# A change to a kernel

A Trainium2 kernel in Tile for eight cores. Each change is traced through the code before it is run; then its result is given, and at the end why.

## The inputs

From the reference program:

~~~python
D_MODEL = 1024
BATCH = 1
SEQ = 2048
DEPTH = 1
CHUNK = 64
N_META = 16
META_PAD = CHUNK - N_META
GDN_HEADS = 8
GDN_DK = 128
GDN_DV = 128
GDN_CONV = 4
GDN_QK_W = GDN_HEADS * GDN_DK
GDN_V_W = GDN_HEADS * GDN_DV
SWA_HEADS = 16
SWA_KV_HEADS = 4
SWA_GROUPS = SWA_HEADS // SWA_KV_HEADS
SWA_HD = 64
SWA_Q_W = SWA_HEADS * SWA_HD
SWA_KV_W = SWA_KV_HEADS * SWA_HD
WINDOW = 128
WINDOW_CHUNKS = WINDOW // CHUNK
N_BRANCH = 2
IN_WIDTHS = (GDN_QK_W, GDN_QK_W, GDN_V_W, GDN_V_W, GDN_HEADS, GDN_HEADS,
             SWA_Q_W, SWA_KV_W, SWA_KV_W, SWA_Q_W, D_MODEL, D_MODEL)
IN_VALUE_SEGMENTS = (2, 8)
DEEPNORM_ALPHA = (2.0 * DEPTH) ** 0.25
DEEPNORM_BETA = (8.0 * DEPTH) ** -0.25
LN_EPS = 1e-5
RMS_EPS = 1e-6
L2_EPS = 1e-6
kernel_name = "hybrid_gdn_swa_sink_alibi_metatoken_deepnorm"
~~~

The reference program's inputs, by name, type and shape, before any split over the cores:

~~~text
x: bfloat16 [1, 2048, 1024]
meta_tokens: bfloat16 [16, 1024]
w_in: bfloat16 [1, 1024, 8720]
b_gate: bfloat16 [1, 2048]
conv_w: bfloat16 [1, 4, 3072]
a_log: bfloat16 [1, 8]
dt_bias: bfloat16 [1, 8]
gdn_norm_w: bfloat16 [1, 128]
sinks: bfloat16 [1, 16]
w_proj_a: bfloat16 [1, 1024, 1024]
w_proj_b: bfloat16 [1, 1024, 1024]
w_out: bfloat16 [1, 1024, 1024]
ln_w: bfloat16 [1, 1024]
ln_b: bfloat16 [1, 1024]
~~~

## The kernel

This version passes the check below.

~~~python
import collections
import numpy as np
import ml_dtypes
import concourse.bass as bass
import concourse.tile as tile
from concourse import mybir
from concourse.kernels.custom_comms.mesh import tile_mesh_allgather_device, tile_mesh_alltoall_device
F32 = mybir.dt.float32
BF16 = mybir.dt.bfloat16
ACTF = mybir.ActivationFunctionType
ALU = mybir.AluOpType
AX = mybir.AxisListType
BF = ml_dtypes.bfloat16
GROUPS = [list(range(8))]
LP = 2176
UNITS = 17
NEG = -1.0e30
ALPHA = 2.0 ** 0.25
QSCALE_LN = -0.5 * float(np.log(128.0))
LEVELS = (1, 2, 4, 8, 16, 32, 64)
HALF = ((0, 9), (9, 8))
def input_shard_spec():
    return {}
def _tables():
    j = np.arange(128)[:, None]
    i = np.arange(128)[None, :]
    t = {}
    t["ident"] = np.eye(128, dtype=np.float32).astype(BF)
    lm = np.zeros((128, 7, 128), np.float32)
    for n, s in enumerate(LEVELS):
        lm[:, n] = -1.0 * ((j // (2 * s) == i // (2 * s)) & ((j // s) % 2 == 0) & ((i // s) % 2 == 1))
    t["lmask"] = lm.astype(BF)
    t["cmask"] = np.where(i >= j, 0.0, NEG).astype(np.float32).astype(BF)
    tri = np.zeros((128, 2, 128), np.float32)
    tri[:, 0] = j <= i
    tri[:, 1] = 1.0
    t["tri"] = tri
    for n, (_, nu) in enumerate(HALF):
        w = 2 * nu
        sel = np.zeros((3 * w, w), np.float32)
        for m in range(3):
            sel[m * w + np.arange(w), np.arange(w)] = 1.0
        t["sel%d" % n] = sel.astype(BF)
    slopes = np.exp2(-8.0 * np.arange(1, 17) / 16.0)
    qi = np.arange(64)[:, None]
    band = np.zeros((8, 128, 192), np.float32)
    meta = np.zeros((8, 128, 72), np.float32)
    for h in range(16):
        rows = slice(64 * (h % 2), 64 * (h % 2) + 64)
        band[h // 2, rows] = -8.0 * slopes[h] * np.abs(128 + qi - np.arange(192)[None, :])
        for c in range(4):
            meta[h // 2, rows, 16 * c:16 * c + 16] = -8.0 * slopes[h] * (16 + 64 * c + qi - np.arange(16)[None, :])
        meta[h // 2, rows, 64:72] = -8.0 * slopes[h] * 256.0 * np.arange(8)[None, :]
    t["band"] = band
    t["metab"] = meta
    return t
def kernel(tc, ins, outs):
    nc = tc.nc
    T = {k: nc.inline_tensor(v, name="tb_" + k) for k, v in _tables().items()}
    x = ins["x"]
    w_in = ins["w_in"][0, :, :].rearrange("(ko p) n -> p ko n", p=128)
    V, S, G, PE = nc.vector, nc.scalar, nc.gpsimd, nc.tensor
    pid = nc.sync.partition_id()
    pidv = nc.vector.partition_id()
    pidg = nc.gpsimd.partition_id()
    with (
        tc.sbuf_pool(name="const", bufs=1) as cp,
        tc.sbuf_pool(name="main", bufs=1) as mp,
        tc.sbuf_pool(name="wts", bufs=2) as wp,
        tc.sbuf_pool(name="rot", bufs=2) as rp,
        tc.psum_pool(name="psA", bufs=2) as psA,
        tc.psum_pool(name="psB", bufs=3) as psB,
        tc.psum_pool(name="psC", bufs=1) as psC,
        tc.psum_pool(name="psD", bufs=2) as psD,
    ):
        def bank(dtype=F32, n=512):
            return psB.tile([128, n], dtype, tag="g", name="gbank")
        def cload(name, shape, src, dt=F32, eng=None):
            tl = cp.tile(shape, dt, tag=name, name=name)
            (eng or nc.gpsimd).dma_start(tl[:], src)
            return tl
        xT = mp.tile([128, 8, LP], BF16, name="xT", tag="xT")
        wo_ = mp.tile([128, 8, 912], BF16, name="wown", tag="wown")
        WQ, WK, WV, WZ, WQB, WKK, WZB, WVB = 0, 128, 256, 384, 512, 640, 768, 896
        def own(dst, src, n):
            nc.sync.dma_start(wo_[:, :, dst:dst + n], w_in[:, :, src])
        def xload(t0, n):
            nc.sync.dma_start_transpose(xT[:, :, 128 + t0:128 + t0 + n], x[0, t0:t0 + n, :])
        xload(0, 256)
        nc.sync.dma_start_transpose(xT[:, :, 112:128], ins["meta_tokens"][:, :])
        own(WK, bass.ds(1024 + pid * 128, 128), 128)
        xload(256, 256)
        own(WQ, bass.ds(pid * 128, 128), 128)
        own(WV, bass.ds(2048 + pid * 128, 128), 128)
        own(WVB, bass.ds(4096, 16), 16)
        xload(512, 512)
        own(WKK, bass.ds(5136 + (pid // 2) * 64, 64), 64)
        own(WKK + 64, bass.ds(5392 + (pid // 2) * 64, 64), 64)
        xload(1024, 512)
        own(WQB, bass.ds(4112 + pid * 128, 128), 128)
        xload(1536, 512)
        own(WZ, bass.ds(3072 + pid * 128, 128), 128)
        own(WZB, bass.ds(5648 + pid * 128, 128), 128)
        ident = cload("ident", [128, 128], T["ident"][:, :], BF16)
        pk = cp.tile([128, 128], BF16, name="pk")
        V.memset(pk[:], 0.0)
        for kind, off in ((0, 1024), (1, 0), (2, 2048)):
            nc.gpsimd.dma_start(pk[4 * kind:4 * kind + 4, :], ins["conv_w"][0, :, bass.ds(off + pidg * 128, 128)])
        nc.gpsimd.dma_start(pk[16:32, :], ins["b_gate"][0, :].rearrange("(t p) -> t p", p=128))
        nc.gpsimd.dma_start(pk[32:33, :], ins["gdn_norm_w"][:, :])
        alogb = cload("alogb", [128, 1], ins["a_log"][0:1, bass.ds(pidg, 1)].to_broadcast([128, 1]), BF16)
        dtb = cload("dtb", [128, 1], ins["dt_bias"][0:1, bass.ds(pidg, 1)].to_broadcast([128, 1]), BF16)
        tri = cload("tri", [128, 2, 128], T["tri"][:, :, :], F32)
        sel = [cload("sel%d" % n, [6 * nu, 2 * nu], T["sel%d" % n][:, :], BF16) for n, (_, nu) in enumerate(HALF)]
        cmask = cload("cmask", [128, 128], T["cmask"][:, :], BF16)
        lmask = cload("lmask", [128, 7, 128], T["lmask"][:, :, :], BF16)
        sinkb = cp.tile([128, 1], BF16, name="sinkb")
        for two in range(2):
            nc.gpsimd.dma_start(sinkb[64 * two:64 * two + 64], ins["sinks"][0:1, bass.ds(pidg * 2 + two, 1)].to_broadcast([64, 1]))
        ones1 = cp.tile([128, 1], BF16, name="ones1")
        V.memset(ones1[:], 1.0)
        mhalf = cp.tile([128, 4], F32, name="mhalf")
        V.memset(mhalf[:], -0.5)
        eps6 = cp.tile([128, 1], F32, name="eps6")
        V.memset(eps6[:], 1e-6)
        G.memset(xT[:, :, 0:112], 0.0)
        kqf = mp.tile([128, 2, LP], BF16, name="kq", tag="kq")
        G.memset(kqf[:, :, 0:112], 0.0)
        vTf = mp.tile([128, LP], BF16, name="vT", tag="vT")
        G.memset(vTf[:, 0:112], 0.0)
        kb = mp.tile([128, LP], BF16, name="kb")
        G.memset(kb[:, 0:112], 0.0)
        qb = mp.tile([128, 2048], BF16, name="qb")
        zs = mp.tile([128, 16, 128], BF16, name="zs")
        yb = mp.tile([128, 8, 2, 128], BF16, name="yb")
        vN = mp.tile([128, UNITS, 64], BF16, name="vN")
        bav = cp.tile([128, UNITS, 16], F32, name="bav")
        ssq = cp.tile([128, 2, UNITS], F32, name="ssq")
        def vba(u0, n):
            pt = psC.tile([128, 6, 16], F32, tag="t", name="vbp")
            for k in range(n):
                for ko in range(8):
                    PE.matmul(pt[:, k], xT[:, ko, 128 * (u0 + k):128 * (u0 + k) + 128], wo_[:, ko, WVB:WVB + 16], start=ko == 0, stop=ko == 7)
            V.tensor_copy(bav[:, u0:u0 + n], pt[:, :n])
        def proj512(woff, g):
            pm = psA.tile([128, 512], F32, tag="mm", name="pm")
            for ko in range(8):
                PE.matmul(pm[:], wo_[:, ko, woff:woff + 128], xT[:, ko, 128 + 512 * g:640 + 512 * g], start=ko == 0, stop=ko == 7)
            return pm
        raws = {}
        def proj_kqv(g, kind):
            n = 528 if g == 0 else 512
            base = 112 if g == 0 else 128 + 512 * g
            raw = mp.tile([128, 532], BF16, tag=("T1", "U1", "U2")[kind], name="raw", bufs=2)
            if g == 0:
                pp = psC.tile([128, 16], F32, tag="t", name="prep")
                for ko in range(8):
                    PE.matmul(pp[:], wo_[:, ko, (WK, WQ, WV)[kind]:(WK, WQ, WV)[kind] + 128], xT[:, ko, 112:128], start=ko == 0, stop=ko == 7)
                V.memset(raw[:, 0:3], 0.0)
                S.copy(raw[:, 3:19], pp[:])
            else:
                prev = raws[kind]
                V.tensor_copy(raw[:, 0:3], prev[0][:, prev[1]:prev[1] + 3])
            raws[kind] = (raw, n)
            pm = proj512((WK, WQ, WV)[kind], g)
            S.copy(raw[:, 3 + n - 512:3 + n], pm[:])
            if kind == 2:
                pv = psA.tile([128, 512], F32, tag="mm", name="pconv")
                o0 = n - 512
                for jj in range(4):
                    PE.matmul(pv[:], dg[:, jj], raw[:, o0 + jj:o0 + jj + 512], start=jj == 0, stop=jj == 3)
                S.activation(vTf[:, base + o0:base + n], pv[:], ACTF.Silu)
                if g == 0:
                    pw = psC.tile([128, 16], F32, tag="t", name="prepc")
                    for jj in range(4):
                        PE.matmul(pw[:], dg[:, jj], raw[:, jj:jj + 16], start=jj == 0, stop=jj == 3)
                    S.activation(vTf[:, base:base + 16], pw[:], ACTF.Silu)
                return
            acc = mp.tile([128, 528], F32, tag="acc", name="acc", bufs=2)
            tap = pkT[:, 4 * kind + 3:4 * kind + 4]
            if g == 0:
                S.activation(acc[:, 0:16], pp[:], ACTF.Identity, scale=tap)
            S.activation(acc[:, n - 512:n], pm[:], ACTF.Identity, scale=tap)
            for jj in range(3):
                V.scalar_tensor_tensor(acc[:, :n], raw[:, jj:jj + n], pkT[:, 4 * kind + jj:4 * kind + jj + 1], acc[:, :n], ALU.mult, ALU.add)
            S.activation(kqf[:, kind, base:base + n], acc[:, :n], ACTF.Silu)
        def norms(g):
            u0, n = (0, 5) if g == 0 else (1 + 4 * g, 4)
            ps = psC.tile([128, 2, 5], F32, tag="t", name="pss")
            for kind in range(2):
                sq = mp.tile([128, 640], BF16, tag="pp", name="sq", bufs=2)
                kv_ = kqf[:, kind, 128 * u0:128 * (u0 + n)]
                S.activation(sq[:, :128 * n], kv_, ACTF.Square)
                for k in range(n):
                    PE.matmul(ps[:, kind, k:k + 1], sq[:, 128 * k:128 * k + 128], ones1[:], start=True, stop=True)
            V.tensor_copy(ssq[:, :, u0:u0 + n], ps[:, :, :n])
        fill = collections.deque()
        def run(gen, rate=1.0):
            due = 0.0
            for _ in gen:
                due += rate
                while due >= 1.0:
                    due -= 1.0
                    if fill:
                        fill.popleft()()
        def merge(a, b):
            done = [False, False]
            while not all(done):
                for n, g_ in enumerate((a, b)):
                    if not done[n]:
                        try:
                            next(g_)
                            yield
                        except StopIteration:
                            done[n] = True
        def drain(keep=0):
            while len(fill) > keep:
                fill.popleft()()
        pkp = psC.tile([128, 128], BF16, tag="t", name="pkp")
        PE.transpose(pkp[:], pk[:], ident[:])
        pkT = cp.tile([128, 128], F32, name="pkT")
        V.tensor_copy(pkT[:], pkp[:])
        bgh = cp.tile([128, 16], F32, name="bgh")
        V.tensor_scalar(bgh[:], pkT[:, 16:32], 0.5, None, ALU.mult)
        nwh = cp.tile([128, 1], F32, name="nwh")
        V.tensor_scalar(nwh[:], pkT[:, 32:33], 0.5, None, ALU.mult)
        dg = cp.tile([128, 4, 128], BF16, name="dg")
        for jj in range(4):
            V.tensor_scalar(dg[:, jj], ident[:], pkT[:, 8 + jj:9 + jj], None, ALU.mult)
        for g in range(4):
            proj_kqv(g, 0)
            if g > 0:
                norms(g - 1)
            proj_kqv(g, 1)
            proj_kqv(g, 2)
            vba(*((0, 5) if g == 0 else (1 + 4 * g, 4)))
        norms(3)
        ea = cp.tile([128, 1], F32, name="ea")
        S.activation(ea[:], alogb[:], ACTF.Exp)
        dtf = cp.tile([128, 1], F32, name="dtf")
        V.tensor_copy(dtf[:], dtb[:])
        y = cp.tile([128, 2, UNITS], F32, name="y_sp")
        V.tensor_scalar(y[:, 0], bav[:, :, bass.ds(pidv, 1)].rearrange("p u o -> p (u o)"), -1.0, None, ALU.mult)
        V.tensor_scalar(y[:, 1], bav[:, :, bass.ds(pidv + 8, 1)].rearrange("p u o -> p (u o)"), dtf[:], None, ALU.add)
        ya = cp.tile([128, 2, UNITS], F32, name="ya_sp")
        V.scalar_tensor_tensor(ya[:], y[:], -1.0, y[:], ALU.mult, ALU.max)
        S.activation(ya[:], ya[:], ACTF.Exp, scale=-1.0)
        S.activation(ya[:], ya[:], ACTF.Ln, bias=1.0)
        lnna = cp.tile([128, 2, UNITS], F32, name="lnna")
        S.activation(lnna[:], ssq[:], ACTF.Ln, bias=eps6[:])
        V.tensor_scalar(lnna[:, 0], lnna[:, 0], -0.5, None, ALU.mult)
        V.tensor_scalar(lnna[:, 1], lnna[:, 1], -0.5, QSCALE_LN, ALU.mult, ALU.add)
        V.scalar_tensor_tensor(ya[:], y[:], 0.0, ya[:], ALU.max, ALU.add)
        gb = cp.tile([128, 2, UNITS], F32, name="gb")
        V.tensor_scalar(gb[:, 0], ya[:, 0], -1.0, None, ALU.mult)
        V.tensor_scalar(gb[:, 1], ya[:, 1], ea[:], -1.0, ALU.mult, ALU.mult)
        ps_gc = psC.tile([128, 2, UNITS], F32, tag="t", name="ps_gc")
        PE.matmul(ps_gc[:, 0], tri[:, 0], gb[:, 1], start=True, stop=True)
        PE.matmul(ps_gc[:, 1], tri[:, 1], gb[:, 1], start=True, stop=True)
        gc = cp.tile([128, 2, UNITS], F32, name="gc")
        V.tensor_copy(gc[:], ps_gc[:])
        S32 = cp.tile([128, 128], F32, name="S32")
        hs = [dict(), dict()]
        def factors(hf):
            u0, nu = HALF[hf]
            us = slice(u0, u0 + nu)
            lnn = lnna[:, :, us]
            col = cp.tile([128, nu], F32, name=f"col{hf}")
            V.tensor_tensor(col[:], lnn[:, 0], gc[:, 0, us], ALU.subtract)
            rw = cp.tile([128, nu, 2], F32, name=f"rw{hf}")
            fl = cp.tile([128, 4, nu], F32, name=f"fl{hf}")
            V.tensor_tensor(fl[:, 0], lnn[:, 0], gc[:, 0, us], ALU.add)
            V.tensor_tensor(fl[:, 0], fl[:, 0], gb[:, 0, us], ALU.add)
            V.tensor_copy(rw[:, :, 0], fl[:, 0])
            V.tensor_tensor(rw[:, :, 1], lnn[:, 1], gc[:, 0, us], ALU.add)
            V.tensor_copy(fl[:, 1], gb[:, 0, us])
            V.tensor_tensor(fl[:, 2], col[:], gc[:, 1, us], ALU.add)
            V.tensor_copy(fl[:, 3], gc[:, 1, us])
            fac = cp.tile([128, 4, nu], F32, name=f"fac{hf}")
            S.activation(fac[:], fl[:], ACTF.Exp)
            w = 2 * nu
            w3 = cp.tile([128, 3, w], BF16, name=f"w3{hf}")
            rwf = rw[:].rearrange("p u b -> p (u b)")
            res = cp.tile([128, w], F32, name=f"res{hf}")
            V.tensor_copy(w3[:, 0], rwf)
            V.tensor_tensor(res[:], rwf, w3[:, 0], ALU.subtract)
            V.tensor_copy(w3[:, 1], res[:])
            V.tensor_tensor(w3[:, 2], res[:], w3[:, 1], ALU.subtract)
            ps_r = psC.tile([128, 128], BF16, tag="t", name="ps_r")
            PE.transpose(ps_r[:3 * w], w3[:].rearrange("p a b -> p (a b)"), ident[:])
            rT = cp.tile([3 * w, 128], BF16, name=f"rT{hf}")
            V.tensor_copy(rT[:], ps_r[:3 * w])
            hs[hf].update(col=col, fac=fac, rT=rT, w=w)
        def gram(hf):
            u0, nu = HALF[hf]
            d = hs[hf]
            w = d["w"]
            kq, vT = kqf[:, :, 128 * u0:], vTf[:, 128 * u0:]
            ba = mp.tile([128, 9, 2, 128], BF16, name="ba", tag="big", bufs=8)
            R = mp.tile([128, 9, 256], BF16, name="R", tag="big", bufs=8)
            qk_ = mp.tile([128, 2, 9, 128], BF16, name="qk_", tag="big", bufs=8)
            qdT, kd = qk_[:, 0], qk_[:, 1]
            d.update(ba=ba, qdT=qdT, R=R, kd=kd)
            starts = ([0] if nu == 9 else []) + list(range(nu % 2, nu, 2))
            for b0 in starts:
                n = 1 if (nu == 9 and b0 == 0) else 2
                pe_ = bank()
                pg = psA.tile([128, 512], F32, tag="mm", name="pg")
                PE.matmul(pe_[:, :n * 256], ident[:], cmask[:].unsqueeze(1).to_broadcast([128, 2 * n, 128]), start=True, stop=False)
                for k in range(n):
                    i = b0 + k
                    for kind in range(2):
                        PE.matmul(pe_[:, k * 256 + kind * 128:k * 256 + kind * 128 + 128], sel[hf][:, 2 * i + kind:2 * i + kind + 1].to_broadcast([3 * w, 128]), d["rT"][:], start=False, stop=kind == 1 and k == n - 1)
                    tk = slice(128 * i, 128 * i + 128)
                    PE.matmul(pg[:, k * 256:k * 256 + 256], kq[:, 0, tk], kq[:, :, tk], start=True, stop=True)
                ee = rp.tile([128, 2, 256], BF16, tag="ee", name="ee", bufs=2)
                for k in range(n):
                    S.activation(ee[:, k], pe_[:, k * 256:k * 256 + 256], ACTF.Exp, bias=d["col"][:, b0 + k:b0 + k + 1])
                V.tensor_tensor(ba[:, b0:b0 + n].rearrange("p a b c -> p (a b c)"), pg[:, :n * 256], ee[:, :n].rearrange("p a b -> p (a b)"), ALU.mult)
                yield
            for b0 in range(nu % 2, nu, 4):
                pq = bank()
                for k in range(4):
                    PE.matmul(pq[:, k * 128:(k + 1) * 128], sel[hf][:, 2 * (b0 + k) + 1:2 * (b0 + k) + 2].to_broadcast([3 * w, 128]), d["rT"][:], start=True, stop=True)
                eq = rp.tile([128, 512], BF16, tag="ee", name="eq", bufs=2)
                S.activation(eq[:], pq[:], ACTF.Exp)
                V.tensor_tensor(qdT[:, b0:b0 + 4].rearrange("p a b -> p (a b)"), eq[:], kq[:, 1, 128 * b0:128 * b0 + 512], ALU.mult)
                yield
            for b0, n in (((0, 5), (5, 4)) if nu == 9 else ((0, 4), (4, 4))):
                pk_ = psC.tile([128, 8, 128], BF16, tag="t", name="pk_")
                pv_ = psD.tile([128, 8, 128], BF16, tag="s", name="pv_")
                for k in range(n):
                    tk = slice(128 * (b0 + k), 128 * (b0 + k) + 128)
                    PE.transpose(pk_[:, k], kq[:, 0, tk], ident[:])
                    PE.transpose(pv_[:, k], vT[:, tk], ident[:])
                def sc(m):
                    return d["fac"][:, m, b0:b0 + n].unsqueeze(2).to_broadcast([128, n, 128])
                V.tensor_tensor(R[:, b0:b0 + n, 128:256], pk_[:, :n], sc(0), ALU.mult)
                V.tensor_tensor(kd[:, b0:b0 + n], pk_[:, :n], sc(2), ALU.mult)
                V.tensor_tensor(R[:, b0:b0 + n, 0:128], pv_[:, :n], sc(1), ALU.mult)
                yield
        def inverse(hf):
            u0, nu = HALF[hf]
            d = hs[hf]
            ba, R = d["ba"], d["R"]
            grp = [dict(b=0, n=1, L=5)] if nu == 9 else []
            grp += [dict(b=b0, n=4, L=7) for b0 in range(nu % 2, nu, 4)]
            for gi, st in enumerate(grp):
                st["i"] = gi if hf == 0 else gi + 3
            def new(nm, st, bufs=2):
                alias = {"T1": "T1", "T3": "T1", "T2": "acc", "T4": "acc", "U1": "U1", "U3": "U1", "U2": "U2", "U4": "U2"}
                tag = f"{nm}{st['i']}"
                return mp.tile([128, st["n"], 128], BF16, tag=alias.get(tag, tag), name=nm, bufs=bufs)
            def mk(st, lv):
                n = st["n"]
                M = new("M", st, 1)
                V.tensor_tensor(M[:], ba[:, st["b"]:st["b"] + n, 0], lmask[:, lv].unsqueeze(1).to_broadcast([128, n, 128]), ALU.mult)
                return M
            def v3(ap, n):
                return ap[:, :n * 128].rearrange("p (a b) -> p a b", b=128)
            for st in grp:
                n = st["n"]
                M = mk(st, 0)
                U = new("U", st)
                V.tensor_tensor(U[:], M[:], ident[:].unsqueeze(1).to_broadcast([128, n, 128]), ALU.add)
                pt = psC.tile([128, 8, 128], BF16, tag="t", name="ptT")
                for k in range(n):
                    PE.transpose(pt[:, k], U[:, k], ident[:])
                Tm = new("T", st)
                S.copy(Tm[:], pt[:, :n])
                st.update(U=U, T=Tm)
                yield
            for lv in range(1, 7):
                s_ = LEVELS[lv]
                def cols(ap, odd):
                    return ap.rearrange("p (b t s) -> p b t s", t=2, s=s_)[:, :, odd]
                def cols3(ap, odd):
                    return ap.rearrange("p n (b t s) -> p n b t s", t=2, s=s_)[:, :, :, odd]
                for st in grp:
                    if lv >= st["L"]:
                        continue
                    n = st["n"]
                    M = mk(st, lv)
                    py = bank()
                    for k in range(n):
                        PE.matmul(py[:, k * 128:(k + 1) * 128], M[:, k], st["T"][:, k], start=True, stop=True)
                    Y = new("Y", st, 1)
                    S.copy(Y[:], v3(py, n))
                    st["Y"] = Y
                    yield
                for st in grp:
                    if lv >= st["L"]:
                        continue
                    n = st["n"]
                    Y, U, Tm = st["Y"], st["U"], st["T"]
                    last = lv == st["L"] - 1
                    pu = bank()
                    def half(h):
                        return pu[:, h * 256:h * 256 + n * 64]
                    def upd(h):
                        return half(h).rearrange("p (n b s) -> p n b s", n=n, s=s_)
                    for k in range(n):
                        PE.matmul(half(0)[:, k * 64:(k + 1) * 64], Y[:, k], cols(U[:, k], 1), start=True, stop=True)
                    if not last:
                        for k in range(n):
                            PE.matmul(half(1)[:, k * 64:(k + 1) * 64], U[:, k], cols(Y[:, k], 0), start=True, stop=True)
                        tv = cols3(Tm[:], 0)
                        V.tensor_tensor(tv, upd(1), tv, ALU.add)
                    uv = cols3(U[:], 1)
                    V.tensor_tensor(uv, upd(0), uv, ALU.add)
                    yield
            uw = mp.tile([128, 9, 256], BF16, name="uw", tag="big", bufs=8)
            d["uw"] = uw
            for st in grp:
                for k0 in range(0, st["n"], 2):
                    n2 = min(2, st["n"] - k0)
                    p2 = bank()
                    b = st["b"] + k0
                    for k in range(n2):
                        PE.matmul(p2[:, k * 256:(k + 1) * 256], st["U"][:, k0 + k], R[:, b + k], start=True, stop=True)
                    p2v = p2[:, :n2 * 256].rearrange("p (a b) -> p a b", a=n2)
                    S.copy(uw[:, b:b + n2, 0:128], p2v[:, :, 0:128])
                    V.tensor_scalar(uw[:, b:b + n2, 128:256], p2v[:, :, 128:256], -1.0, None, ALU.mult)
                    yield
        yaT = [mp.tile([128, 8, 128], BF16, name=f"yaT{h}", tag=f"yaT{h}") for h in range(2)]
        st_ = {}
        def scan(hf):
            if hf == 0:
                st_["Sb"] = mp.tile([128, UNITS, 128], BF16, name="Sb", tag="vT")
            Sb = st_["Sb"]
            u0, nu = HALF[hf]
            d = hs[hf]
            ba, uw, kd, qdT, fac = d["ba"], d["uw"], d["kd"], d["qdT"], d["fac"]
            qm = mp.tile([128, 2, 9, 128], BF16, name="qm", tag="big", bufs=8)
            qe, MT = qm[:, 0], qm[:, 1]
            d["qe"] = qe
            for b in range(nu % 2, nu, 2):
                pz = bank()
                for k in range(2):
                    PE.matmul(pz[:, k * 128:k * 128 + 128], uw[:, b + k, 128:256], ba[:, b + k, 1], start=True, stop=True)
                    PE.matmul(pz[:, 256 + k * 128:384 + k * 128], uw[:, b + k, 128:256], kd[:, b + k], start=True, stop=True)
                V.tensor_tensor(qe[:, b:b + 2], pz[:, 0:256].rearrange("p (a b) -> p a b", a=2), qdT[:, b:b + 2], ALU.add)
                S.copy(MT[:, b:b + 2], pz[:, 256:512].rearrange("p (a b) -> p a b", a=2))
                yield
            for i in range(nu):
                u = u0 + i
                if u < UNITS - 1:
                    pn = bank()
                    PE.matmul(pn[:, 0:128], kd[:, i], uw[:, i, 0:128], start=True, stop=u == 0)
                    if u > 0:
                        PE.matmul(pn[:, 0:128], MT[:, i], Sb[:, u], start=False, stop=True)
                        V.scalar_tensor_tensor(Sb[:, u + 1], S32[:], fac[:, 3, i:i + 1], pn[:, 0:128], ALU.mult, ALU.add)
                        V.scalar_tensor_tensor(S32[:], S32[:], fac[:, 3, i:i + 1], pn[:, 0:128], ALU.mult, ALU.add)
                    else:
                        V.tensor_copy(Sb[:, 1], pn[:, 0:128])
                        V.tensor_copy(S32[:], pn[:, 0:128])
                    yield
        def scan_out(hf):
            u0, nu = HALF[hf]
            d = hs[hf]
            ba, uw, qe, Sb = d["ba"], d["uw"], d["qe"], st_["Sb"]
            for i in range(nu):
                u = u0 + i
                if u % 4 == 0 and u > 0:
                    g4 = (u - 4) // 4
                    i0 = i - 3
                    po = bank()
                    for k in range(4):
                        o_ = po[:, k * 128:(k + 1) * 128]
                        PE.matmul(o_, ba[:, i0 + k, 1], uw[:, i0 + k, 0:128], start=True, stop=False)
                        PE.matmul(o_, qe[:, i0 + k], Sb[:, u - 3 + k], start=False, stop=True)
                    ss = rp.tile([128, 4], F32, tag="ss", name="ss")
                    for k in range(4):
                        jk = rp.tile([128, 128], BF16, tag="jk", name="jk")
                        S.activation(jk[:], po[:, k * 128:(k + 1) * 128], ACTF.Square, scale=128.0 ** -0.5, accum_out=ss[:, k:k + 1])
                    rr = rp.tile([128, 4], F32, tag="rr", name="rr")
                    G.tensor_scalar(rr[:], ss[:], 1e-6, None, ALU.add)
                    G.tensor_tensor(rr[:], rr[:], mhalf[:], ALU.pow)
                    yt = rp.tile([128, 4, 128], BF16, tag="yt", name="yt", bufs=1)
                    for k in range(4):
                        V.scalar_tensor_tensor(yt[:, k], po[:, k * 128:(k + 1) * 128], rr[:, k:k + 1], zs[:, 4 * g4 + k], ALU.mult, ALU.mult)
                    pt = psC.tile([128, 8, 128], BF16, tag="t", name="ptY")
                    for k in range(4):
                        PE.transpose(pt[:, k], yt[:, k], ident[:])
                    S.activation(yaT[hf][:, 4 * (g4 % 2):4 * (g4 % 2) + 4], pt[:, 0:4], ACTF.Identity, scale=nwh[:])
                    yield
        def f_kk(g):
            def f():
                n, c0 = (640, 0) if g == 0 else (512, 128 + 512 * g)
                vb = rp.tile([128, 640], BF16, tag="vb", name="vb", bufs=1)
                pm = proj512(WKK, g)
                if g == 0:
                    pp = psD.tile([128, 16], F32, tag="s", name="prep")
                    for ko in range(8):
                        PE.matmul(pp[:], wo_[:, ko, WKK:WKK + 128], xT[:, ko, 112:128], start=ko == 0, stop=ko == 7)
                    V.memset(vb[64:128, 0:112], 0.0)
                    S.copy(kb[0:64, 112:128], pp[0:64])
                    S.copy(vb[64:128, 112:128], pp[64:128])
                S.copy(kb[0:64, 128 + 512 * g:640 + 512 * g], pm[0:64])
                S.copy(vb[64:128, n - 512:n], pm[64:128])
                nc.sync.dma_start(kb[64:128, c0:c0 + n], kb[0:64, c0:c0 + n])
                pt = psD.tile([128, 5, 64], BF16, tag="s", name="ptv")
                for k in range(n // 128):
                    PE.transpose(pt[:, k], vb[64:128, 128 * k:128 * k + 128], ident[64:128, 64:128])
                V.tensor_copy(vN[:, c0 // 128:(c0 + n) // 128], pt[:, :n // 128])
            return f
        def f_qb(g):
            def f():
                pm = proj512(WQB, g)
                S.copy(qb[:, 512 * g:512 * g + 512], pm[:])
            return f
        def f_kqv(g, kind):
            return lambda: proj_kqv(g, kind)
        def f_z(g):
            def f():
                pm = psA.tile([128, 512], F32, tag="mm", name="pm")
                for k in range(4):
                    for ko in range(8):
                        PE.matmul(pm[:, k * 128:(k + 1) * 128], xT[:, ko, 128 * (4 * g + k + 1):128 * (4 * g + k + 2)], wo_[:, ko, WZ:WZ + 128], start=ko == 0, stop=ko == 7)
                th = rp.tile([128, 512], BF16, tag="ee", name="th", bufs=2)
                S.activation(th[:], pm[:], ACTF.Tanh, scale=0.5)
                zv = zs[:, 4 * g:4 * g + 4].rearrange("p a b -> p (a b)")
                S.copy(zv, pm[:])
                G.tensor_scalar(th[:], th[:], 1.0, None, ALU.add)
                G.tensor_tensor(zv, zv, th[:], ALU.mult)
            return f
        def f_zb(g):
            def f():
                pm = proj512(WZB, g)
                th = rp.tile([128, 512], BF16, tag="ee", name="th", bufs=2)
                S.activation(th[:], pm[:], ACTF.Tanh, scale=0.5)
                zv = yb[:, 4 * (g % 2):4 * (g % 2) + 4, g // 2]
                S.copy(zv, pm[:].rearrange("p (a b) -> p a b", a=4))
                G.tensor_scalar(th[:], th[:], 1.0, None, ALU.add)
                G.tensor_tensor(zv, zv, th[:].rearrange("p (a b) -> p a b", a=4), ALU.mult)
            return f
        xo = mp.tile([128, 8, 2, 128], BF16, name="xo", tag="xo")
        gt = mp.tile([128, 16, 256], BF16, name="gt")
        gw = {}
        def gload(t):
            w = wp.tile([128, 8, 512], BF16, tag="w", name="w")
            nc.sync.dma_start(w[:], w_in[:, :, 6672 + 512 * t:7184 + 512 * t])
            gw[t] = w
        def f_gate(t, g2):
            def f():
                if t == 0 and g2 == 0:
                    for h in range(2):
                        V.tensor_copy(xo[:, :, h], xT[:, :, bass.ds(pidv * 128 + (128 + 1024 * h), 128)])
                w = gw[t]
                pm = psA.tile([128, 512], F32, tag="mm", name="pm")
                for k in range(2):
                    ct = t * 4 + g2 + k
                    for ko in range(8):
                        PE.matmul(pm[:, k * 256:k * 256 + 256], w[:, ko, (g2 + k) * 128:(g2 + k + 1) * 128], xo[:, ko].rearrange("p a b -> p (a b)"), start=ko == 0, stop=ko == 7)
                    S.activation(gt[:, ct], pm[:, k * 256:k * 256 + 256], ACTF.Tanh, scale=0.5, bias=bgh[:, ct:ct + 1])
                if g2 == 2 and t < 2:
                    gload(t + 2)
            return f
        sw = {}
        def swa_setup():
            bqf = mp.tile([128, 2, 4, 208], F32, name="bq", tag="kq")
            bqs = [bqf[:, i] for i in range(2)]
            metab = mp.tile([128, 72], F32, name="metab")
            band = mp.tile([128, 192], F32, name="band")
            nc.sync.dma_start(band[:], T["band"][bass.ds(pid, 1), :, :].rearrange("o p c -> (o p) c"))
            nc.sync.dma_start(metab[:], T["metab"][bass.ds(pid, 1), :, :].rearrange("o p c -> (o p) c"))
            for t_ in bqs:
                V.tensor_copy(t_[:, :, 0:192], band[:].unsqueeze(1).to_broadcast([128, 4, 192]))
            sinkf = mp.tile([128, 1], F32, name="sinkf")
            V.tensor_copy(sinkf[:], sinkb[:])
            sink2 = mp.tile([128, 1], F32, name="sink2")
            V.tensor_scalar(sink2[:], sinkb[:], float(np.log(2.0)), None, ALU.add)
            vS = mp.tile([128, 16, 64], BF16, name="vS")
            vQ = mp.tile([80, 2, 16, 64], BF16, name="vQ")
            nc.sync.dma_start(vS[0:64, :, :], vN[64:128, 0:16, :])
            nc.sync.dma_start(vS[64:128, :, :], vN[0:64, 1:17, :])
            nc.sync.dma_start(vQ[0:64, 0], vN[0:64, 1:17, :])
            nc.sync.dma_start(vQ[0:64, 1], vN[64:128, 1:17, :])
            for e in range(2):
                nc.sync.dma_start(vQ[64:80, e], vN[112:128, 0:1, :].to_broadcast([16, 16, 64]))
            sw.update(bqs=bqs, metab=metab, sinkf=sinkf, sink2=sink2, vS=vS, vQ=vQ)
        sq_st = {}
        def swa_scores(q, bi):
            def f():
                bq, metab, sinkf = sw["bqs"][bi], sw["metab"], sw["sinkf"]
                if q == 0:
                    V.tensor_scalar(bq[:, 0, 0:128], bq[:, 0, 0:128], 8.0 * NEG, None, ALU.add)
                    V.tensor_scalar(bq[:, 1, 0:64], bq[:, 1, 0:64], 8.0 * NEG, None, ALU.add)
                G.tensor_scalar(bq[:, :, 192:208], metab[:, 0:64].rearrange("p (a b) -> p a b", a=4), metab[:, 64 + q:65 + q], None, ALU.add)
                mx = rp.tile([128, 4], F32, tag="mx", name="mx")
                sc = mp.tile([128, 4, 208], F32, tag="sc", name="sc", bufs=2)
                for k2 in range(0, 4, 2):
                    ps = psD.tile([128, 512], F32, tag="s", name="psS")
                    for k in range(2):
                        c0 = 4 * q + k2 + k
                        for two in range(2):
                            rows = slice(64 * two, 64 * two + 64)
                            lq = qb[rows, 64 * c0:64 * c0 + 64]
                            PE.matmul(ps[rows, 208 * k:208 * k + 192], lq, kb[rows, 64 * c0:64 * c0 + 192], start=True, stop=True)
                            PE.matmul(ps[rows, 208 * k + 192:208 * k + 208], lq, kb[rows, 112:128], start=True, stop=True)
                    for k in range(2):
                        V.tensor_tensor_reduce(sc[:, k2 + k], ps[:, 208 * k:208 * k + 208], bq[:, k2 + k], 0.125, sinkf[:], ALU.add, ALU.max, mx[:, k2 + k:k2 + k + 1])
                sq_st[q] = (mx, sc)
            return f
        def swa_exp(q):
            def f():
                mx, sc = sq_st[q]
                nm = rp.tile([128, 4], F32, tag="nm", name="nm")
                V.tensor_scalar(nm[:], mx[:], -1.0, None, ALU.mult)
                sm = rp.tile([128, 4], F32, tag="sm", name="sm")
                es = rp.tile([128, 4], F32, tag="es", name="es")
                S.activation(es[:], mx[:], ACTF.Exp, scale=-1.0, bias=sw["sink2"][:])
                pp = mp.tile([128, 4, 208], BF16, tag="pp", name="pp", bufs=2)
                for k in range(4):
                    S.activation(pp[:, k], sc[:, k], ACTF.Exp, bias=nm[:, k:k + 1], accum_out=sm[:, k:k + 1])
                V.scalar_tensor_tensor(sm[:], sm[:], 2.0, es[:], ALU.mult, ALU.add)
                V.reciprocal(sm[:], sm[:])
                G.tensor_tensor(pp[:], pp[:], sm[:].unsqueeze(2).to_broadcast([128, 4, 208]), ALU.mult)
                sq_st[q] = pp
            return f
        def swa_pv(q):
            def f():
                pp = sq_st[q]
                ptp = psC.tile([128, 8, 128], BF16, tag="t", name="ptp")
                pta, ptb = ptp[:, 0:4], ptp[:, 4:8]
                for k in range(4):
                    PE.transpose(pta[:, k], pp[:, k, 0:128], ident[:])
                for k in range(4):
                    PE.transpose(ptb[:80, k], pp[:, k, 128:208], ident[:])
                pT = mp.tile([128, 8, 128], BF16, tag="pT", name="pT", bufs=2)
                S.copy(pT[:, 0:4], pta)
                V.tensor_copy(pT[:80, 4:8], ptb[:80])
                po = psD.tile([128, 512], F32, tag="s", name="poS")
                for k in range(4):
                    c0 = 4 * q + k
                    vp = vN[:, c0 // 2] if c0 % 2 == 0 else sw["vS"][:, c0 // 2]
                    vq = sw["vQ"][:, c0 % 2, c0 // 2]
                    for two in range(2):
                        rows = slice(64 * two, 64 * two + 64)
                        PE.matmul(po[rows, k * 64:k * 64 + 64], vp, pT[:, k, rows], start=True, stop=False)
                        PE.matmul(po[rows, k * 64:k * 64 + 64], vq, pT[:80, 4 + k, rows], start=False, stop=True)
                h, dd = divmod(2 * q, 8)
                V.tensor_tensor(yb[:, dd:dd + 2, h], po[:, 0:256].rearrange("p (a b) -> p a b", a=2), yb[:, dd:dd + 2, h], ALU.mult)
            return f
        wpb = ins["w_proj_b"][0, :, :].rearrange("(ko p) n -> p ko n", p=128)
        wpa = ins["w_proj_a"][0, :, :].rearrange("(ko p) n -> p ko n", p=128)
        wpo = ins["w_out"][0, :, :].rearrange("(ko p) n -> p ko n", p=128)
        def a2a(h):
            yaI.append(mp.tile([128, 8, 128], BF16, name=f"yaI{h}", tag="yaI0" if h == 0 else "yaT0"))
            tile_mesh_alltoall_device(tc, yaI[h][:], yaT[h][:], replica_groups=GROUPS, stream=f"a{h}")
        yaI = []
        factors(0)
        factors(1)
        for g in range(2):
            f_kk(g)()
            f_qb(g)()
        for g in range(2, 4):
            fill.append(f_kk(g))
            fill.append(f_qb(g))
        run(gram(0), 0.3)
        run(gram(1), 0.3)
        drain()
        run(inverse(0), 0)
        swa_setup()
        gload(0)
        gload(1)
        zat = {0: (f_zb(0), f_z(0)), 1: (f_zb(1), f_z(1)), 2: (f_z(2),), 3: (f_zb(2),), 4: (f_z(3),), 5: (f_zb(3),)}
        def swa():
            order = [1, 2, 3, 4, 5, 6, 7, 0]
            for n, q in enumerate(order):
                swa_scores(q, n % 2)()
                swa_exp(q)()
                yield
                for f in zat.get(n, ()):
                    f()
                    yield
                if n > 0:
                    swa_pv(order[n - 1])()
                    yield
            swa_pv(0)()
            yield
        def gates():
            for t in range(4):
                for g2 in (0, 2):
                    yield
                    f_gate(t, g2)()
                    yield
        def step(gen, n):
            for _ in range(n):
                if next(gen, 0) == 0:
                    return False
            return True
        def mix3(a, b, na, nb):
            more = True
            while more:
                ra = step(a, na)
                rb = step(b, nb)
                more = ra or rb
        sg = swa()
        inv, sc0, sc1 = inverse(1), scan(0), scan(1)
        step(inv, 4)
        while step(inv, 2):
            step(sc0, 1)
        run(sc0, 0)
        step(sg, 9)
        mix3(sg, scan_out(0), 4, 1)
        a2a(0)
        run(sc1, 0)
        run(scan_out(1), 0)
        run(gates(), 0)
        ybI = mp.tile([128, 8, 256], BF16, name="ybI", tag="vQ")
        tile_mesh_alltoall_device(tc, ybI[:], yb[:].rearrange("p d h i -> p d (h i)"), replica_groups=GROUPS, stream="b")
        a2a(1)
        big = mp.tile([128, 8 * LP], BF16, name="late_big", tag="xT")
        every = big[:, 0:8192].rearrange("p (r n) -> p r n", r=8)
        wo2 = [big[:, 8192 + 4096 * t:12288 + 4096 * t].rearrange("p (ko n) -> p ko n", ko=8) for t in range(2)]
        lb = mp.tile([128, 7296], BF16, name="late_b", tag="wown")
        lnw, lnb = lb[:, 0:1024], lb[:, 1024:2048]
        xown = lb[:, 2048:4096].rearrange("p (h n) -> p h n", h=2)
        mixb = lb[:, 4096:6144].rearrange("p (c h n) -> p c h n", c=8, h=2)
        wb = []
        for t in range(2):
            w = wp.tile([128, 8, 512], BF16, tag="w", name="w")
            nc.sync.dma_start(w[:], wpb[:, :, 512 * t:512 * t + 512])
            wb.append(w)
        for t in range(2):
            nc.sync.dma_start(wo2[t], wpo[:, :, 512 * t:512 * t + 512])
        nc.gpsimd.dma_start(lnw, ins["ln_w"][0:1, :].to_broadcast([128, 1024]))
        nc.gpsimd.dma_start(lnb, ins["ln_b"][0:1, :].to_broadcast([128, 1024]))
        for h in range(2):
            nc.sync.dma_start(xown[:, h], x[0, bass.ds(pid * 128 + 1024 * h, 128), :])
        wa = []
        def f_projb(t, g2):
            def f():
                pm = psA.tile([128, 512], F32, tag="mm", name="pm")
                for k in range(2):
                    for ko in range(8):
                        PE.matmul(pm[:, k * 256:k * 256 + 256], wb[t][:, ko, (g2 + k) * 128:(g2 + k + 1) * 128], ybI[:, ko], start=ko == 0, stop=ko == 7)
                ct = t * 4 + g2
                V.scalar_tensor_tensor(mixb[:, ct:ct + 2].rearrange("p a h b -> p (a h b)"), gt[:, 8 + ct:10 + ct].rearrange("p a b -> p (a b)"), 1.0, pm[:], ALU.add, ALU.mult)
                if g2 == 2:
                    w = wp.tile([128, 8, 512], BF16, tag="w", name="w")
                    nc.sync.dma_start(w[:], wpa[:, :, 512 * t:512 * t + 512])
                    wa.append(w)
            return f
        def tail(h):
            rsd = mp.tile([128, 1024], F32, name="rsd", tag="sc", bufs=2)
            S.activation(rsd[:], xown[:, h], ACTF.Copy, scale=ALPHA)
            mix = mp.tile([128, 8, 128], BF16, name="mix", tag="pT", bufs=2)
            for t in range(2):
                pm = psA.tile([128, 512], F32, tag="mm", name="pm")
                for k in range(4):
                    for ko in range(8):
                        PE.matmul(pm[:, k * 128:k * 128 + 128], wa[t][:, ko, k * 128:k * 128 + 128], yaI[h][:, ko], start=ko == 0, stop=ko == 7)
                m1 = mp.tile([128, 4, 128], BF16, tag="pp", name="m1", bufs=2)
                V.scalar_tensor_tensor(m1[:], gt[:, 4 * t:4 * t + 4, 128 * h:128 * h + 128], 1.0, pm[:].rearrange("p (a b) -> p a b", a=4), ALU.add, ALU.mult)
                V.tensor_tensor(mix[:, 4 * t:4 * t + 4], m1[:], mixb[:, 4 * t:4 * t + 4, h], ALU.add)
                yield
            st = cp.tile([128, 2, 6], F32, tag="st", name="st")
            for t in range(2):
                pm = psA.tile([128, 512], F32, tag="mm", name="pm")
                for ko in range(8):
                    PE.matmul(pm[:], mix[:, ko], wo2[t][:, ko], start=ko == 0, stop=ko == 7)
                V.scalar_tensor_tensor(rsd[:, 512 * t:512 * t + 512], pm[:], 0.5, rsd[:, 512 * t:512 * t + 512], ALU.mult, ALU.add)
                V.bn_stats(st[:, t], rsd[:, 512 * t:512 * t + 512])
                yield
            mv = cp.tile([128, 2], F32, tag="mv", name="mv")
            V.bn_aggr(mv[:], st[:])
            rs = cp.tile([128, 1], F32, tag="rs", name="rs")
            G.tensor_scalar(rs[:], mv[:, 1:2], 1e-5, None, ALU.add)
            G.tensor_tensor(rs[:], rs[:], mhalf[:, 0:1], ALU.pow)
            fin = mp.tile([128, 1024], BF16, name="fin", tag="pT", bufs=2)
            V.scalar_tensor_tensor(rsd[:], rsd[:], mv[:, 0:1], lnw, ALU.subtract, ALU.mult)
            ov = outs[0][0, 1024 * h:1024 * h + 1024, :].rearrange("(r p) n -> p r n", p=128)
            for c in range(2):
                cs = slice(512 * c, 512 * c + 512)
                V.scalar_tensor_tensor(fin[:, cs], rsd[:, cs], rs[:], lnb[:, cs], ALU.mult, ALU.add)
                if h == 0:
                    ev = big[:, 4096 * c:4096 * c + 4096].rearrange("p (r n) -> p r n", r=8)
                else:
                    ev = wp.tile([128, 8, 512], BF16, tag="w", name="ev")[:]
                tile_mesh_allgather_device(tc, ev, fin[:, cs], "R p f -> S p R f", replica_groups=GROUPS, stream=f"o{c}")
                for r in range(0, 8, 4):
                    nc.sync.dma_start(ov[:, r:r + 4, cs], ev[:, r:r + 4])
            yield
        for t in range(2):
            for g2 in (0, 2):
                f_projb(t, g2)()
        run(tail(0), 0)
        run(tail(1), 0)
~~~

## The check

Each version is built for the chip and then run in the instruction-level simulator with its race detector on. The run must end, and the outputs must be finite and agree with the reference within bounds. A version can fail by a data race, a semaphore race, a deadlock, NaN or inf, wrong values, a read of memory that it has not written, or a refusal by the build. The simulator fills memory that was never written with NaN and refuses most reads of bytes that still belong to an earlier tile. Tile gives a tile its slot at its first write; tiles of one tag take their slots in the order in which the code first writes them, while other ready work may be reordered; a deadlock over slots is found when the kernel is built.

## Change 1, to the kernel above

~~~diff
--- before.py
+++ after.py
@@ -4,6 +4,7 @@
 import concourse.bass as bass
 import concourse.tile as tile
 from concourse import mybir
+from concourse.libnrt import ArmIdentity, get_dma_mask_from_physical
 from concourse.kernels.custom_comms.mesh import tile_mesh_allgather_device, tile_mesh_alltoall_device
 F32 = mybir.dt.float32
 BF16 = mybir.dt.bfloat16
@@ -19,6 +20,8 @@
 QSCALE_LN = -0.5 * float(np.log(128.0))
 LEVELS = (1, 2, 4, 8, 16, 32, 64)
 HALF = ((0, 9), (9, 8))
+NODE = 128
+PHYS = {a.logical: a.pa for a in (ArmIdentity(k, n=NODE) for k in range(NODE))}
 def input_shard_spec():
     return {}
 def _tables():
@@ -771,20 +774,38 @@
             G.tensor_tensor(rs[:], rs[:], mhalf[:, 0:1], ALU.pow)
             fin = mp.tile([128, 1024], BF16, name="fin", tag="pT", bufs=2)
             V.scalar_tensor_tensor(rsd[:], rsd[:], mv[:, 0:1], lnw, ALU.subtract, ALU.mult)
-            ov = outs[0][0, 1024 * h:1024 * h + 1024, :].rearrange("(r p) n -> p r n", p=128)
             for c in range(2):
                 cs = slice(512 * c, 512 * c + 512)
                 V.scalar_tensor_tensor(fin[:, cs], rsd[:, cs], rs[:], lnb[:, cs], ALU.mult, ALU.add)
-                if h == 0:
-                    ev = big[:, 4096 * c:4096 * c + 4096].rearrange("p (r n) -> p r n", r=8)
-                else:
-                    ev = wp.tile([128, 8, 512], BF16, tag="w", name="ev")[:]
-                tile_mesh_allgather_device(tc, ev, fin[:, cs], "R p f -> S p R f", replica_groups=GROUPS, stream=f"o{c}")
-                for r in range(0, 8, 4):
-                    nc.sync.dma_start(ov[:, r:r + 4, cs], ev[:, r:r + 4])
+            gather(h, fin)
             yield
+        def gather(h, fin):
+            ov = outs[0][0, 1024 * h:1024 * h + 1024, :].rearrange("(r p) n -> p r n", p=128)
+            if h == 0:
+                ev = [every[:, 2 * t:2 * t + 2] for t in range(4)]
+            else:
+                ev = [mp.tile([128, 2, 1024], BF16, name="ev", tag="big", bufs=8)[:] for _ in range(4)]
+            with tc.collective(replica_groups=GROUPS, shared_outs=ev if h else [ev[0]], sems=1, stream=f"o{h}") as cc:
+                (recv,) = cc.sems
+                for arm in tc.SwitchCoreId([mybir.EngineType.Pool], n=NODE):
+                    rank = arm.logical % 8
+                    first = PHYS[arm.logical - rank]
+                    if rank:
+                        cc.remote_dma(ev[rank // 2][:, rank % 2], fin[:], remote_sem=recv, pid=first.pnc, routing_id=first.rid,
+                                      dma_engine_mask=get_dma_mask_from_physical(arm.pa.phys, first.phys))
+                    else:
+                        cc.wait_entry_barrier(synchronizes=[fin[:]])
+                        n = sum(get_dma_mask_from_physical(PHYS[arm.logical + r].phys, first.phys).bit_count() for r in range(1, 8))
+                        cc.wait_inc(recv, n, acquire=ev)
+            nc.sync.dma_start(ov[:, 0], fin[:])
+            nc.sync.dma_start(ov[:, 1], ev[0][:, 1])
+            for t in range(1, 4):
+                nc.sync.dma_start(ov[:, 2 * t:2 * t + 2], ev[t])
         for t in range(2):
             for g2 in (0, 2):
                 f_projb(t, g2)()
-        run(tail(0), 0)
-        run(tail(1), 0)
+        t0, t1 = tail(0), tail(1)
+        step(t0, 4)
+        step(t1, 2)
+        run(t0, 0)
+        run(t1, 0)
~~~

### Trace

1. The diff, in order.
 - Import hunk: adds `ArmIdentity` and `get_dma_mask_from_physical`.
 - Constants: `NODE = 128`, and `PHYS` maps each logical core to its physical address.
 - `tail(h)`: drops `ov`, the two column all-gathers on streams `o0`/`o1` and their output DMAs. It now calls `gather(h, fin)` after both column halves of `fin` are written.
 - `gather`: for h=0 `ev` is four views of `every` in `late_big` (tag `xT`). For h=1 it is four new tiles of tag `big`. It adds a collective with one semaphore, a Pool switch over 128 arms, and five output DMAs on SP.
 - Driver: `tail(0)` and `tail(1)` are interleaved by `step`.

2. Interleaving: `tail` yields twice in the projection loop, twice in the output loop and once at the end. `step(t0, 4)` therefore stops after the second `V.bn_stats(st[:, t], ...)` of h=0. `step(t1, 2)` stops before the h=1 `st` tile is created. `next(gen, 0)` returns None at each yield, and None == 0 is false, so the steps count properly.
 - Tag `st` has one slot: h=0 `st` is written, and h=1 `st` comes only after `run(t0, 0)` has traced `V.bn_aggr(mv[:], st[:])`. `mv` and `rs` likewise come in the order 0, 1.

3. Does `pT` (bufs=2) deadlock now that both mixes precede the first `fin`? The order of first writes is mix0, mix1, fin0, fin1.
 - fin0 needs mix0's slot. Its last readers are the `wo2` matmuls of h=0, already traced in `step(t0, 4)`.
 - fin1 needs mix1's slot, whose matmuls precede it in `run(t1, 0)`.
 - `sc` holds rsd0 and rsd1, two slots for two tiles. The `pp` tag serves m1 in order, each read at once by the add into `mix`. No cycle.

4. Do the `wp` tiles still fit? Before, h=1 `ev` took tag `w`. That use is gone, and `wa` keeps its two tiles. `wa[0]` and `wa[1]` are read by both tails before anything could replace them. This closes.

5. Sizes: `every` is [128, 8, 1024] and `every[:, 2 * t:2 * t + 2]` is [128, 2, 1024], so t=3 ends at column 8192, where `wo2[0]` begins. There is no overlap.
 - An h=1 `ev` tile is 2·1024·2 = 4096 bytes against 9·256·2 = 4608 bytes for `R` in tag `big`, so the slot does not grow.
 - The earlier users of `big` are six from the two `gram` calls, two `uw` and two `qm`: ten tiles through eight slots. Their last readers are in `scan_out(1)`, long before.

6. Receive layout on rank 0: rank 1 writes `ev[0][:, 1]`, rank 2 `ev[1][:, 0]`, rank 7 `ev[3][:, 1]`. Rank 0's own rows stay in `fin`. The outputs are `ov[:, 0]` from `fin`, `ov[:, 1]` from `ev[0][:, 1]`, and `ov[:, 2 * t:2 * t + 2]` from `ev[t]`. On rank 0 every byte read has a writer, and `ev[0][:, 0]`, which nobody writes, is not read. Rows r·128 match the old `(r p)` order.

7. Semaphore count: rank 0 waits for the sum of the mask bit counts over r = 1..7. Each sender passes `get_dma_mask_from_physical(arm.pa.phys, first.phys)`, with the same argument order as the waiter's sum. The Trainium skill says that a DMA's engines finish independently and that only the full count means all data has landed. The wait is for the sum of all seven, so a partial mix cannot meet it unless a sender increments by another amount, which lies inside `remote_dma` and is not printed. The two collectives use separate streams `o0` and `o1`.

8. Entry order: rank 0 calls `cc.wait_entry_barrier(synchronizes=[fin[:]])` and the senders call only `remote_dma`. Whether a sender waits for rank 0's readiness is inside the collective and not printed, so no verdict rests on it. For h=0, `shared_outs` names only `ev[0]`, but all four views belong to the one tile `late_big`; for h=1 all four tiles are listed.

9. What do ranks 1 to 7 do after the switch? The lines `nc.sync.dma_start(ov[:, 1], ev[0][:, 1])` and `nc.sync.dma_start(ov[:, 2 * t:2 * t + 2], ev[t])` stand outside `tc.SwitchCoreId`, so all eight cores issue them. Who writes `ev` on core 3? The destination of its `cc.remote_dma(ev[1][:, 1], ...)` carries `pid=first.pnc`, so those bytes land in core 0's SBUF. No arm has core 3 or any other core above 0 as a destination, and `cc.wait_inc(recv, n, acquire=ev)` runs only in the rank 0 arm.

10. What lies in those bytes on core 3 for h=0? `late_big` takes the slot of `xT`. Its local writes are `nc.sync.dma_start(wo2[t], ...)`, at columns 8192 to 16383. Columns 0 to 8191 were last written as `xT`, by `xload` and the 0:112 memset. The SP DMA reads columns 1024 to 2047 for `ov[:, 1]` and 2048 to 8191 for the rest: bytes of an earlier tile. In the old code the all-gather delivered all eight shards to each core, so these bytes had a writer everywhere.

11. The same for h=1: the four `ev` tiles reuse `big` slots last holding `ba`, `R`, `qk_`, `uw` or `qm`. Ranks 1 to 7 write none of them and read `ev[0][:, 1]` and `ev[1..3]` whole.

12. Could the read be harmless? Tile may count the collective as a writer of `shared_outs`, which satisfies the scheduler but puts no data on ranks 1 to 7. The check refuses most reads of bytes that still belong to an earlier tile. Even without that refusal, `ov[:, 0]` on core 3 gets core 3's own rows (384 to 511) in rows 0 to 127, so that core's output is wrong. Only a check that looks at core 0 alone, with the collective marking the shared buffers as owned on every core, would let this through. Neither is in the printed lines.

13. Races in what remains: the Trainium skill says that a DMA which reads what an earlier one wrote must follow its completion semaphore. On rank 0 the output DMAs follow `acquire=ev`. `fin` is only read after its two vector writes, and no later tile takes its slot. No race shows.

14. Weighing: slots, shapes, layout and the count on rank 0 hold. The fault is the unguarded output DMAs on ranks 1 to 7, which read receive buffers that nothing fills there; h=0 meets it first and on every schedule. Wrong output values on those cores would come second. The forecast is a refused read of another tile's bytes. The remaining doubt is whether the shared buffers count as owned on every core and only core 0's result is compared.

Verdict before the run: it reads memory that it has not written, or goes out of bounds (chance of passing: 42 in 100).

### Result

The version read memory that it had not written, or went out of bounds.

~~~text
concourse.bass_interp.WorkerFailure: Worker process crashed during simulation: 2 (exit code 1), 3 (exit code 1), 4 (exit code 1), 5 (exit code 1), 6 (exit code 1), 7 (exit code 1), 8 (exit code 1)
Worker 2 raised RuntimeError: Attempt to read data for sbuf tensor late_big_2889 (id: 293) accessed memory that's potentially conflicting with
- xT_124 (line 85, id: 6)
(The other workers' errors are in this exception's `raised`, and on stderr.)
~~~

## Why change 1 failed

Another version passed the same check. Against the failing version:

~~~diff
--- before.py
+++ after.py
@@ -20,8 +20,8 @@
 QSCALE_LN = -0.5 * float(np.log(128.0))
 LEVELS = (1, 2, 4, 8, 16, 32, 64)
 HALF = ((0, 9), (9, 8))
-NODE = 128
-PHYS = {a.logical: a.pa for a in (ArmIdentity(k, n=NODE) for k in range(NODE))}
+NODES = 512
+PHYS = {(a.node_id_4, a.logical): a.pa for a in (ArmIdentity(k, n=NODES) for k in range(NODES))}
 def input_shard_spec():
     return {}
 def _tables():
@@ -785,17 +785,20 @@
                 ev = [every[:, 2 * t:2 * t + 2] for t in range(4)]
             else:
                 ev = [mp.tile([128, 2, 1024], BF16, name="ev", tag="big", bufs=8)[:] for _ in range(4)]
+            for e in ev:
+                G.memset(e.bitcast(F32), 0.0)
             with tc.collective(replica_groups=GROUPS, shared_outs=ev if h else [ev[0]], sems=1, stream=f"o{h}") as cc:
                 (recv,) = cc.sems
-                for arm in tc.SwitchCoreId([mybir.EngineType.Pool], n=NODE):
+                for arm in tc.SwitchCoreId([mybir.EngineType.Pool], n=NODES):
                     rank = arm.logical % 8
-                    first = PHYS[arm.logical - rank]
+                    nd = arm.node_id_4
+                    first = PHYS[nd, arm.logical - rank]
                     if rank:
                         cc.remote_dma(ev[rank // 2][:, rank % 2], fin[:], remote_sem=recv, pid=first.pnc, routing_id=first.rid,
                                       dma_engine_mask=get_dma_mask_from_physical(arm.pa.phys, first.phys))
                     else:
                         cc.wait_entry_barrier(synchronizes=[fin[:]])
-                        n = sum(get_dma_mask_from_physical(PHYS[arm.logical + r].phys, first.phys).bit_count() for r in range(1, 8))
+                        n = sum(get_dma_mask_from_physical(PHYS[nd, arm.logical + r].phys, first.phys).bit_count() for r in range(1, 8))
                         cc.wait_inc(recv, n, acquire=ev)
             nc.sync.dma_start(ov[:, 0], fin[:])
             nc.sync.dma_start(ov[:, 1], ev[0][:, 1])
~~~

In `gather`, the only receive writes come from `cc.remote_dma(ev[rank // 2][:, rank % 2], fin[:], ..., pid=first.pnc, ...)`. Each group's senders aim at its rank 0, so ranks 1 to 7 receive nothing. The output DMAs, `nc.sync.dma_start(ov[:, 1], ev[0][:, 1])` and the `ev[t]` loop, stand outside `tc.SwitchCoreId`, so every core issues them. For h=0, `ev` is a view of `late_big`, tagged `xT`. On those cores columns 1024 to 8191 still hold `xT`, because locally `late_big` is written only from column 8192 by the `wo2` loads. The wait does not hold these cores back: a reader after the join waits for the largest count that any arm announced, and the join pads the other arms up to that count, so on ranks 1 to 7 the output DMAs go ahead with no data delivered. Worker 2's message names exactly this pair, `late_big_2889` against `xT_124`. Seven workers, 2 to 8, crashed and worker 1 is not listed, which fits rank 0 alone being filled (likely numbering).

The rule comes from the check: most reads of bytes that still belong to an earlier tile are refused, and this DMA's read is one of them.

The repair's `G.memset(e.bitcast(F32), 0.0)` gives the bytes a local writer on every core. It removes the refused read, but ranks 1 to 7 then store their own `fin` in the first 128 rows of each half of the output and zeros in the other 896. The same diff widens the switch to 512 arms and keys `PHYS` by node; the destination is still the group's rank 0, so that part gives the refused bytes no writer. It silences the check and does not deliver data to them.

On a chip the same DMA would read stale `xT` bytes and store wrong rows on seven cores. By the code, rank 0 alone would be right; whether another core's output is used is not printed.

The trace in hindsight. Steps 9 and 10 decided it: all cores issue the output DMAs, while sends reach only rank 0, so the `late_big` bytes still belong to `xT`. Step 9 is right that core 3's bytes land in core 0's SBUF, but its "any other core above 0" holds only within the first group of eight: `first` is `PHYS[arm.logical - rank]`, so the arms of later groups aim at cores 8, 16 and so on. Step 9 is also wrong that `cc.wait_inc(recv, n, acquire=ev)` runs in the rank 0 arm: by default it executes nothing and only declares a count, for which later accesses of `ev` wait. Step 10's list of the writers of `xT` leaves out the transposing load of `meta_tokens` into `xT[:, :, 112:128]`, which does not change its conclusion. Step 12's doubt, whether shared buffers count as owned everywhere, is settled only in part: naming `ev[0]` in `shared_outs` did not cover all that ranks 1 to 7 read from `late_big`, but the message names no columns, so whether the named view itself counted stays open. Its other doubt is probably settled by the passing version, which leaves zeros on ranks 1 to 7, so their rows are likely not compared. Steps 7 and 8 left unprinted `remote_dma` and barrier behaviour open without resting the verdict on it. Step 12's second fault, wrong rows on other cores, remains in the passing version.

To carry over. When an all-gather becomes a gather to one rank, list for every core who writes each receive buffer and check that the output DMAs after the switch read only bytes written on that core.
